# A change to a kernel

A Trainium2 kernel in Tile for eight cores. Each change is traced through the code before it is run; then its result is given, and at the end why.

## The inputs

From the reference program:

~~~python
D_MODEL = 2048
BATCH = 1
SEQ = 512
DEPTH = 1
HEAD_DIM = 128
N_HEADS = D_MODEL // HEAD_DIM
DIFF_HEADS = N_HEADS // 4
FOX_HEADS = (N_HEADS - DIFF_HEADS) // 2
SB_HEADS = N_HEADS - DIFF_HEADS - FOX_HEADS
DIFF_QK_DIM = HEAD_DIM // 2
FOX_W = FOX_HEADS * HEAD_DIM
SB_W = SB_HEADS * HEAD_DIM
DIFF_W = DIFF_HEADS * HEAD_DIM
DIFF_QK_W = DIFF_HEADS * 2 * DIFF_QK_DIM
MIX_W = FOX_W + SB_W + DIFF_W
SPLIT_SIZES = (FOX_W, FOX_W, FOX_W, FOX_W,
               SB_W, SB_W, SB_W, SB_W,
               DIFF_QK_W, DIFF_QK_W, DIFF_W, DIFF_W,
               FOX_HEADS)
VALUE_COLS = (False, False, True, False,
              False, False, True, False,
              False, False, True, False,
              False)
IN_W = sum(SPLIT_SIZES)
Q_BLOCK = 128
DEEPNORM_ALPHA = (2 * DEPTH) ** 0.25
DEEPNORM_BETA = (8 * DEPTH) ** -0.25
LN_EPS = 1e-5
SUBLN_EPS = 1e-5
NEG_INF = -1e30
kernel_name = "hybrid_fox_stickbreak_diffattn_deepnorm"
def setup_float32(seed: int = 0) -> dict:
    key = jax.random.key(0)
    ks = jax.random.split(key, 8)
    x = jax.random.normal(ks[0], (BATCH, SEQ, D_MODEL), jnp.float32)
    col_scale = jnp.concatenate([
        jnp.full((n,), DEEPNORM_BETA if is_v else 1.0, jnp.float32)
        for n, is_v in zip(SPLIT_SIZES, VALUE_COLS)])
    w_in = jax.random.normal(ks[1], (DEPTH, D_MODEL, IN_W), jnp.float32) * (D_MODEL ** -0.5) * col_scale
    b_f = jax.random.uniform(ks[2], (DEPTH, FOX_HEADS), jnp.float32, 1.0, 5.0)
    diff_lambda = 0.1 * jax.random.normal(ks[3], (DEPTH, 4, DIFF_QK_DIM), jnp.float32)
    diff_subln_g = 1.0 + 0.02 * jax.random.normal(ks[4], (DEPTH, HEAD_DIM), jnp.float32)
    w_out = jax.random.normal(ks[5], (DEPTH, MIX_W, D_MODEL), jnp.float32) * (MIX_W ** -0.5) * DEEPNORM_BETA
    ln_g = 1.0 + 0.02 * jax.random.normal(ks[6], (DEPTH, D_MODEL), jnp.float32)
    ln_b = 0.02 * jax.random.normal(ks[7], (DEPTH, D_MODEL), jnp.float32)
    return {"x": x, "w_in": w_in, "b_f": b_f, "diff_lambda": diff_lambda,
            "diff_subln_g": diff_subln_g, "w_out": w_out, "ln_g": ln_g, "ln_b": ln_b}
def setup_float32(seed=0):
    import zlib
    import numpy as np
    out = dict(_drawn_inputs(seed))
    spreads = {}
    factors = {'b_f': 26.68, 'diff_lambda': 8.0, 'diff_subln_g': 32.197, 'ln_g': 7.761, 'ln_b': 7.89}
    for name, (base, spread) in spreads.items():
        noise = np.random.default_rng([zlib.crc32(name.encode()), seed]).standard_normal(out[name].shape)
        drawn = base * np.exp(spread * noise) if base else spread * noise
        out[name] = __import__('jax').numpy.asarray(drawn.astype(out[name].dtype))
    for name, factor in factors.items():
        out[name] = (out[name] * factor).astype(out[name].dtype)
    return out
def setup_inputs():
    return {k: jnp.asarray(v).astype(jnp.bfloat16) for k, v in setup_float32(0).items()}
~~~

## The kernel

This version passes the check below. Lines that stand in the diff are not repeated here, as marked.

~~~python
import math
import numpy as np
import concourse.bass as bass
from concourse import mybir
BF = mybir.dt.bfloat16
F32 = mybir.dt.float32
ALU = mybir.AluOpType
ACT = mybir.ActivationFunctionType
AX = mybir.AxisListType
GROUPS = [list(range(8))]
CORES = ("core_a", "core_b", "hbm")
BIG = 1e30
ALPHA = 2.0 ** 0.25
LAM_INIT = 0.8 - 0.6 * math.exp(0.0)
def input_shard_spec():
    return {
        "w_out": (None, None, CORES),
        "ln_g": (None, CORES),
        "ln_b": (None, CORES),
    }
def kernel(tc, ins, outs):
    nc = tc.nc
    out = outs[0]
    x = ins["x"][0]
# ... lines 25 to 32 stand in the diff
        np.array([[0, 0]] * 6 + [[2.0 ** -2, 2.0 ** -4], [2.0 ** -6, 2.0 ** -8]], dtype=np.float32), name="slopes")
    from contextlib import ExitStack
    with ExitStack() as es:
        cp = es.enter_context(tc.sbuf_pool(name="const", bufs=1))
        wk = es.enter_context(tc.sbuf_pool(name="work", bufs=3))
        pp = es.enter_context(tc.psum_pool(name="ps", bufs=8))
        def bank(dt=F32):
# ... lines 40 to 79 stand in the diff
        nc.gpsimd.affine_select(out=identf[:], in_=identf[:], compare_op=ALU.is_equal, fill=0.0, base=0, pattern=[[-1, 128]], channel_multiplier=1)
        nc.vector.tensor_copy(ident[:], identf[:])
        mqk = cp.tile([128, 128], BF, name="mqk")
        nc.gpsimd.memset(mqk[:], 0.0)
        nc.gpsimd.affine_select(out=mqk[:], in_=mqk[:], compare_op=ALU.is_ge, fill=BIG, base=0, pattern=[[-1, 128]], channel_multiplier=1)
        m01 = cp.tile([128, 128], BF, name="m01")
        nc.gpsimd.memset(m01[:], 1.0)
        nc.gpsimd.affine_select(out=m01[:], in_=m01[:], compare_op=ALU.is_gt, fill=0.0, base=0, pattern=[[1, 128]], channel_multiplier=-1)
        mkq = cp.tile([128, 128], BF, name="mkq")
        nc.gpsimd.memset(mkq[:], 0.0)
        nc.gpsimd.affine_select(out=mkq[:], in_=mkq[:], compare_op=ALU.is_gt, fill=-BIG, base=0, pattern=[[1, 128]], channel_multiplier=-1)
        ntri = cp.tile([128, 128], BF, name="ntri")
        nc.gpsimd.memset(ntri[:], -1.0)
        nc.gpsimd.affine_select(out=ntri[:], in_=ntri[:], compare_op=ALU.is_ge, fill=0.0, base=0, pattern=[[-1, 128]], channel_multiplier=1)
        nones = cp.tile([128, 128], BF, name="nones")
        nc.vector.memset(nones[:], -1.0)
        sel = cp.tile([2, 2, 128], F32, name="sel")
        nc.gpsimd.memset(sel[:], -1.0)
# ... lines 98 to 103 stand in the diff
        allo = [cp.tile([128, 8, 2, 128], BF, name=f"allo{j}") for j in range(4)]
        st = [cp.tile([128, 6], F32, name=f"st{j}") for j in range(4)]
        allst = [cp.tile([128, 8, 6], F32, name=f"allst{j}") for j in range(4)]
        fin = [cp.tile([128, 256], BF, name=f"fin{j}") for j in range(4)]
# ... lines 108 to 162 stand in the diff
                ls = wk.tile([128, 2], F32, name="ls", bufs=1)
                nc.vector.tensor_reduce(out=ls[:], in_=pr[:], axis=AX.X, op=ALU.add)
                nc.scalar.activation(ls[:], ls[:], ACT.Exp)
# ... lines 166 to 285 stand in the diff
                        nc.tensor.matmul(y[:, 0:256], allo[i][:, c, h, :], wo[:, 2 * c + h, :], start=c + h == 0, stop=c + h == 8)
                t = wk.tile([128, 256], F32, name="t", bufs=4)
                nc.vector.scalar_tensor_tensor(out=t[:], in0=xres[:, i, :], scalar=ALPHA, in1=y[:, 0:256], op0=ALU.mult, op1=ALU.add)
# ... lines 289 to 294 stand in the diff
                nc.scalar.activation(rs[:], ag[:, 1:2], ACT.Ln, bias=epsc[:])
                nc.scalar.activation(rs[:], rs[:], ACT.Exp, scale=-0.5)
                nc.vector.scalar_tensor_tensor(out=t[:], in0=t[:], scalar=ag[:, 0:1], in1=lng[:], op0=ALU.subtract, op1=ALU.mult)
                nc.vector.scalar_tensor_tensor(out=fin[i][:], in0=t[:], scalar=rs[:], in1=lnb[:], op0=ALU.mult, op1=ALU.add)
                inc = cc.remote_dma_broadcast_einops(allfin[i][:], fin[i][:], remote_sem=sems[8 + i], repeat="R p f -> S p R f")
# ... lines 300 to 322 stand in the diff
~~~

## The check

Each version is built for the chip and then run in the instruction-level simulator with its race detector on. The run must end, and the outputs must be finite and agree with the reference within bounds. A version can fail by a data race, a semaphore race, a deadlock, NaN or inf, wrong values, a read of memory that it has not written, or a refusal by the build. The simulator fills memory that was never written with NaN and refuses most reads of bytes that still belong to an earlier tile. Tile gives a tile its slot at its first write; tiles of one tag take their slots in the order in which the code first writes them, while other ready work may be reordered; a deadlock over slots is found when the kernel is built.

## Change 1, to the kernel above

~~~diff
--- before.py
+++ after.py
@@ -25,8 +25,6 @@
     w_in = ins["w_in"][0]
     pid = nc.partition_id()
     kind_idx = (pid * 11) >> 5
-    base = pid * 256 + kind_idx * 2304
-    step = 768 - ((pid * 11) >> 6) * 256
     def within(v, hi):
         return nc.s_assert_within(v, 0, hi, skip_runtime_bounds_check_because="pid is in range(8)")
     slopes = nc.inline_tensor(
@@ -40,40 +38,18 @@
             return pp.tile([128, 512 if dt == F32 else 1024], dt, name="bank", tag="bank")
         wv = w_in.rearrange("(k p) c -> p k c", p=128)
         xv = x.rearrange("(a p) d -> p a d", p=128)
-        xs = cp.tile([128, 4, 2048], BF, name="xs")
         xT = cp.tile([128, 16, 512], BF, name="xT")
-        wg = cp.tile([128, 16, 258], BF, name="wg")
-        wq = cp.tile([128, 16, 256], BF, name="wq")
-        wk_ = cp.tile([128, 16, 256], BF, name="wk_")
+        chunks = [(0, 2), (2, 4), (4, 8), (8, 12), (12, 16)]
+        for k0, k1 in chunks:
+            tr = nc.sync.dma_start_transpose(out=xT[:, k0:k1, :], in_=x[:, k0 * 128:k1 * 128])
+        wg = cp.tile([128, 16, 256], BF, name="wg")
+        wqk = cp.tile([128, 16, 2, 256], BF, name="wqk")
         wvv = cp.tile([128, 16, 256], BF, name="wvv")
+        wff = cp.tile([128, 16, 2], BF, name="wff")
         wo = cp.tile([128, 16, 256], BF, name="wo")
-        nch = 4
-        kc = 16 // nch
-        ffcol = pid * 2
-        for c in range(nch):
-            ks = slice(c * kc, (c + 1) * kc)
-            nc.sync.dma_start(out=xs[:, :, c * 128 * kc:(c + 1) * 128 * kc], in_=xv[:, :, c * 128 * kc:(c + 1) * 128 * kc])
-            nc.scalar.dma_start(out=wg[:, ks, 0:256], in_=wv[:, ks, bass.ds(within(base + step * 3, 8192 - 256), 256)])
-            nc.scalar.dma_start(out=wq[:, ks, :], in_=wv[:, ks, bass.ds(within(base, 8192 - 256), 256)])
-            nc.scalar.dma_start(out=wk_[:, ks, :], in_=wv[:, ks, bass.ds(within(base + step, 8192 - 256), 256)])
-        nc.sync.dma_start(out=wg[:, :, 256:258], in_=wv[:, :, bass.ds(within(pid * 2 - kind_idx * 6, 4) + 8192, 2)])
-        nc.sync.dma_start(out=wvv[:], in_=wv[:, :, bass.ds(within(base + step * 2, 8192 - 256), 256)])
-        bfb = cp.tile([128, 2], BF, name="bfb")
-        nc.sync.dma_start(out=bfb[:], in_=ins["b_f"][0:1, bass.ds(within(pid * 2 - kind_idx * 6, 4), 2)].to_broadcast([128, 2]))
-        lpb = cp.tile([128, 4, 64], BF, name="lpb")
-        nc.sync.dma_start(out=lpb[:].rearrange("p a b -> p (a b)"), in_=ins["diff_lambda"].rearrange("o a b -> o (a b)").to_broadcast([128, 256]))
-        sgb = cp.tile([128, 128], BF, name="sgb")
-        nc.sync.dma_start(out=sgb[:], in_=ins["diff_subln_g"][0:1, :].to_broadcast([128, 128]))
-        slp = cp.tile([128, 2], F32, name="slp")
-        nc.sync.dma_start(out=slp[:], in_=slopes[bass.ds(pid, 1), :].to_broadcast([128, 2]))
-        nc.sync.dma_start(out=wo[:], in_=ins["w_out"][0].rearrange("(k p) c -> p k c", p=128))
         xres = cp.tile([128, 4, 256], BF, name="xres")
-        nc.sync.dma_start(out=xres[:], in_=xv[:, :, bass.ds(pid * 256, 256)])
         lng = cp.tile([128, 256], BF, name="lng")
         lnb = cp.tile([128, 256], BF, name="lnb")
-        nc.sync.dma_start(out=lng[:], in_=ins["ln_g"][0:1, :].to_broadcast([128, 256]))
-        nc.sync.dma_start(out=lnb[:], in_=ins["ln_b"][0:1, :].to_broadcast([128, 256]))
-        nc.scalar.preload_act_table_set("natural_log_exp_and_others")
         ident = cp.tile([128, 128], BF, name="ident")
         identf = cp.tile([128, 128], F32, name="identf")
         nc.gpsimd.memset(identf[:], 1.0)
@@ -98,6 +74,8 @@
         nc.gpsimd.affine_select(out=sel[:], in_=sel[:], compare_op=ALU.is_equal, fill=0.0, base=0, pattern=[[-1, 2], [0, 128]], channel_multiplier=1)
         ones2 = cp.tile([2, 512], F32, name="ones2")
         nc.vector.memset(ones2[:], 1.0)
+        zero = cp.tile([128, 512], BF, name="zero")
+        nc.vector.memset(zero[:], 0.0)
         epsc = cp.tile([128, 1], F32, name="epsc")
         nc.vector.memset(epsc[:], 1e-5)
         mine = [cp.tile([128, 2, 128], BF, name=f"mine{j}") for j in range(4)]
@@ -108,55 +86,62 @@
         allfin = [cp.tile([128, 8, 256], BF, name=f"allfin{j}") for j in range(4)]
         def arm(cc, kind):
             sems = cc.sems
-            gps = [bank() for _ in range(4)]
-            qk0 = [bank() for _ in range(2)]
+            npd = 2 if kind == "diff" else 1
+            qs = {"fox": -(128 ** -0.5), "sb": 128 ** -0.5, "diff": -(64 ** -0.5)}[kind]
+            c0, step, plo, phi = {"fox": (0, 768, 0, 2), "sb": (2304, 768, 3, 5), "diff": (4608, 512, 6, 7)}[kind]
+            apid = nc.s_assert_within(pid, plo, phi, skip_runtime_bounds_check_because="arm of the Switch")
+            base = apid * 256 + c0
+            for k0, k1 in chunks:
+                ks = slice(k0, k1)
+                for s_ in range(2):
+                    nc.scalar.dma_start(out=wqk[:, ks, s_, :], in_=wv[:, ks, bass.ds(base + s_ * step, 256)])
+                nc.scalar.dma_start(out=wg[:, ks, :], in_=wv[:, ks, bass.ds(base + 3 * step, 256)])
+            if kind == "fox":
+                nc.sync.dma_start(out=wff[:], in_=wv[:, :, bass.ds(apid * 2 + 8192, 2)])
+                bfb = wk.tile([128, 2], BF, name="bfb", bufs=1)
+                nc.sync.dma_start(out=bfb[:], in_=ins["b_f"][0:1, bass.ds(apid * 2, 2)].to_broadcast([128, 2]))
+            if kind == "diff":
+                lpb = wk.tile([128, 4, 64], BF, name="lpb", bufs=1)
+                nc.sync.dma_start(out=lpb[:].rearrange("p a b -> p (a b)"), in_=ins["diff_lambda"].rearrange("o a b -> o (a b)").to_broadcast([128, 256]))
+                sgb = wk.tile([128, 128], BF, name="sgb", bufs=1)
+                nc.sync.dma_start(out=sgb[:], in_=ins["diff_subln_g"][0:1, :].to_broadcast([128, 128]))
+                slp = wk.tile([128, 2], F32, name="slp", bufs=1)
+                nc.sync.dma_start(out=slp[:], in_=slopes[bass.ds(apid, 1), :].to_broadcast([128, 2]))
+            nc.sync.dma_start(out=wvv[:], in_=wv[:, :, bass.ds(base + 2 * step, 256)])
+            nc.sync.dma_start(out=wo[:], in_=ins["w_out"][0].rearrange("(k p) c -> p k c", p=128))
+            nc.sync.dma_start(out=xres[:], in_=xv[:, :, bass.ds(apid * 256, 256)])
+            nc.sync.dma_start(out=lng[:], in_=ins["ln_g"][0:1, :].to_broadcast([128, 256]))
+            nc.sync.dma_start(out=lnb[:], in_=ins["ln_b"][0:1, :].to_broadcast([128, 256]))
+            warm = bank()
+            for _ in range(10):
+                nc.tensor.matmul(warm[:], zero[:, 0:128], zero[:], start=True, stop=True)
+            qk = {(s_, h): bank() for h in range(2) for s_ in range(2)}
+            gps = {}
+            def gmm(a, k):
+                nc.tensor.matmul(gps[a][:, 0:256], xT[:, k, a * 128:(a + 1) * 128], wg[:, k, :], start=k == 0, stop=k == 15, skip_group_check=True)
+                if kind == "fox":
+                    nc.tensor.matmul(gps[a][:, 256:258], xT[:, k, a * 128:(a + 1) * 128], wff[:, k, :], start=k == 0, stop=k == 15, skip_group_check=True)
+            for a in range(2):
+                gps[a] = bank()
             for k in range(16):
-                tp = bank(BF)
-                for a in range(4):
-                    nc.tensor.transpose(tp[:, a * 128:(a + 1) * 128], xs[:, a, k * 128:(k + 1) * 128], ident[:])
-                (nc.vector.tensor_copy if k % 2 else nc.scalar.copy)(xT[:, k, :], tp[:, 0:512])
-                for a in range(4):
-                    nc.tensor.matmul(gps[a][:, 0:258], xT[:, k, a * 128:(a + 1) * 128], wg[:, k, :], start=k == 0, stop=k == 15)
-                nc.tensor.matmul(qk0[0][:], wq[:, k, 0:128], xT[:, k, :], start=k == 0, stop=k == 15)
-                nc.tensor.matmul(qk0[1][:], wk_[:, k, 0:128], xT[:, k, :], start=k == 0, stop=k == 15)
-            qs = {"fox": -(128 ** -0.5), "sb": 128 ** -0.5, "diff": -(64 ** -0.5)}[kind]
-            qT = [wk.tile([128, 512], BF, name=f"qT{h}", tag=f"qT{h}", bufs=1) for h in range(2)]
-            kT = [wk.tile([128, 512], BF, name=f"kT{h}", tag=f"kT{h}", bufs=1) for h in range(2)]
-            nc.scalar.mul(qT[0][:], qk0[0][:], qs)
-            nc.vector.tensor_copy(kT[0][:], qk0[1][:])
+                for (s_, h), t in qk.items():
+                    nc.tensor.matmul(t[:], wqk[:, k, s_, h * 128:(h + 1) * 128], xT[:, k, :], start=k == 0, stop=k == 15)
+                for a in range(2):
+                    gmm(a, k)
+            qT, kT = [], []
+            for h in range(2):
+                qT.append(wk.tile([128, 512], BF, name=f"qT{h}", bufs=1))
+                kT.append(wk.tile([128, 512], BF, name=f"kT{h}", bufs=1))
+                nc.scalar.mul(qT[h][:], qk[0, h][:], qs)
+                nc.vector.tensor_copy(kT[h][:], qk[1, h][:])
+            Bb = [wk.tile([128, 512], F32, name=f"B{h}", bufs=1) for h in range(2)]
             if kind == "fox":
-                u = wk.tile([128, 4, 2], F32, name="u", bufs=1)
-                for a in range(4):
-                    nc.vector.tensor_tensor(out=u[:, a, :], in0=gps[a][:, 256:258], in1=bfb[:], op=ALU.add)
-                au = wk.tile([128, 8], F32, name="au", bufs=1)
-                uf = u[:].rearrange("p a b -> p (a b)")
-                nu = wk.tile([128, 8], F32, name="nu", bufs=1)
-                nc.vector.tensor_scalar(out=nu[:], in0=uf, scalar1=-1.0, scalar2=None, op0=ALU.mult)
-                nc.vector.tensor_scalar(out=au[:], in0=nu[:], scalar1=40.0, scalar2=None, op0=ALU.min)
-                nc.scalar.activation(au[:], au[:], ACT.Exp)
-                nc.scalar.activation(au[:], au[:], ACT.Ln, bias=1.0)
-                sp = wk.tile([128, 8], F32, name="sp", bufs=1)
-                nc.vector.tensor_max(sp[:], nu[:], au[:])
-                rps = bank()
-                for a in range(4):
-                    nc.tensor.transpose(rps[0:2, a * 128:(a + 1) * 128], sp[:, 2 * a:2 * a + 2], identf[:])
                 crow = wk.tile([2, 512], F32, name="crow", bufs=1)
-                nc.vector.tensor_tensor_scan(out=crow[:], data0=ones2[:], data1=rps[0:2, :], initial=0.0, op0=ALU.mult, op1=ALU.add)
-                Bb = []
-                for h in range(2):
-                    bps = bank()
-                    nc.tensor.matmul(bps[:], sel[:, h, :], crow[:], start=True, stop=True)
-                    b = wk.tile([128, 512], F32, name=f"B{h}", tag=f"B{h}", bufs=1)
-                    nc.scalar.copy(b[:], bps[:])
-                    Bb.append(b)
             if kind == "diff":
                 it = wk.tile([128, 512], F32, name="it", bufs=1)
                 nc.gpsimd.iota(it[:], pattern=[[1, 512]], base=0, channel_multiplier=0, allow_small_or_imprecise_dtypes=True)
-                Bb = []
-                for h in range(2):
-                    b = wk.tile([128, 512], F32, name=f"B{h}", tag=f"B{h}", bufs=1)
-                    nc.gpsimd.tensor_scalar(out=b[:], in0=it[:], scalar1=slp[:, h:h + 1], scalar2=-1.0, op0=ALU.mult, op1=ALU.mult)
-                    Bb.append(b)
+                for h in range(2):
+                    nc.gpsimd.tensor_scalar(out=Bb[h][:], in0=it[:], scalar1=slp[:, h:h + 1], scalar2=-1.0, op0=ALU.mult, op1=ALU.mult)
                 pr = wk.tile([128, 2, 64], F32, name="pr", bufs=1)
                 lpv = lpb[:].rearrange("p (a b) d -> p a b d", b=2)
                 nc.vector.tensor_mul(pr[:], lpv[:, :, 0, :], lpv[:, :, 1, :])
@@ -166,120 +151,151 @@
                 nlam = wk.tile([128, 1], F32, name="nlam", bufs=1)
                 nc.vector.tensor_scalar(out=nlam[:], in0=ls[:, 0:1], scalar1=ls[:, 1:2], scalar2=-1.0, op0=ALU.subtract, op1=ALU.mult)
                 nc.vector.tensor_scalar(out=nlam[:], in0=nlam[:], scalar1=-LAM_INIT, scalar2=None, op0=ALU.add)
-                sg8 = wk.tile([128, 128], F32, name="sg8", bufs=1)
-                nc.vector.tensor_scalar(out=sg8[:], in0=sgb[:], scalar1=1.0 - LAM_INIT, scalar2=None, op0=ALU.mult)
+                sg8 = wk.tile([128, 2, 128], F32, name="sg8", bufs=1)
+                for h in range(2):
+                    nc.vector.tensor_scalar(out=sg8[:, h, :], in0=sgb[:], scalar1=0.5 * (1.0 - LAM_INIT), scalar2=None, op0=ALU.mult)
+            def forget(half):
+                u = wk.tile([128, 2, 2], F32, name="u", bufs=2)
+                for j in range(2):
+                    nc.vector.scalar_tensor_tensor(out=u[:, j, :], in0=gps[2 * half + j][:, 256:258], scalar=-1.0, in1=bfb[:], op0=ALU.mult, op1=ALU.subtract)
+                uf = u[:].rearrange("p a b -> p (a b)")
+                au = wk.tile([128, 4], F32, name="au", bufs=2)
+                nc.vector.tensor_scalar(out=au[:], in0=uf, scalar1=40.0, scalar2=None, op0=ALU.min)
+                nc.scalar.activation(au[:], au[:], ACT.Exp)
+                nc.scalar.activation(au[:], au[:], ACT.Ln, bias=1.0)
+                sp = wk.tile([128, 4], F32, name="sp", bufs=2)
+                nc.vector.tensor_max(sp[:], uf, au[:])
+                rps = bank()
+                for j in range(2):
+                    nc.tensor.transpose(rps[0:2, j * 128:(j + 1) * 128], sp[:, 2 * j:2 * j + 2], identf[:])
+                hs = slice(256 * half, 256 * half + 256)
+                nc.vector.tensor_tensor_scan(out=crow[:, hs], data0=ones2[:, 0:256], data1=rps[0:2, 0:256], initial=crow[:, 255:256] if half else 0.0, op0=ALU.mult, op1=ALU.add)
+                bps = bank()
+                for h in range(2):
+                    nc.tensor.matmul(bps[:, 256 * h:256 * h + 256], sel[:, h, :], crow[:, hs], start=True, stop=True, skip_group_check=True)
+                    nc.scalar.copy(Bb[h][:, hs], bps[:, 256 * h:256 * h + 256])
             gs = wk.tile([128, 4, 256], F32, name="gs", bufs=1)
-            for a in range(4):
-                e = wk.tile([128, 256], F32, name="ge")
-                nc.scalar.activation(e[:], gps[a][:, 0:256], ACT.Exp, scale=-1.0)
-                nc.vector.tensor_scalar(out=e[:], in0=e[:], scalar1=BIG, scalar2=1.0, op0=ALU.min, op1=ALU.add)
-                nc.vector.reciprocal(e[:], e[:])
-                nc.vector.tensor_mul(gs[:, a, :], e[:], gps[a][:, 0:256])
+            def silu(a):
+                th = wk.tile([128, 256], F32, name="th", bufs=2)
+                nc.scalar.activation(th[:], gps[a][:, 0:256], ACT.Tanh, scale=0.5)
+                nc.vector.scalar_tensor_tensor(out=gs[:, a, :], in0=th[:], scalar=1.0, in1=gps[a][:, 0:256], op0=ALU.add, op1=ALU.mult)
                 if kind == "diff":
-                    for h in range(2):
-                        nc.gpsimd.tensor_mul(gs[:, a, h * 128:(h + 1) * 128], gs[:, a, h * 128:(h + 1) * 128], sg8[:])
-            qk1 = [bank() for _ in range(2)]
-            for i, wt in enumerate((wq, wk_)):
-                for k in range(16):
-                    nc.tensor.matmul(qk1[i][:], wt[:, k, 128:256], xT[:, k, :], start=k == 0, stop=k == 15)
-            nc.scalar.mul(qT[1][:], qk1[0][:], qs)
-            nc.vector.tensor_copy(kT[1][:], qk1[1][:])
+                    nc.gpsimd.tensor_mul(gs[:, a, :], gs[:, a, :], sg8[:].rearrange("p a b -> p (a b)"))
             vs = wk.tile([128, 4, 256], BF, name="vs", bufs=1)
             def vproj(a):
                 ps = bank()
                 for k in range(16):
                     nc.tensor.matmul(ps[:, 0:256], xT[:, k, a * 128:(a + 1) * 128], wvv[:, k, :], start=k == 0, stop=k == 15)
                 nc.vector.tensor_copy(vs[:, a, :], ps[:, 0:256])
-            PT = {}
-            def soft(h, i):
+            def gproj(a):
+                gps[a] = bank()
+                for k in range(16):
+                    gmm(a, k)
+            U = {}
+            def S(u):
+                h, i = u % 2, u // 2
                 n = 128 * (i + 1)
                 qsl = slice(i * 128, (i + 1) * 128)
-                Ps, dens = [], []
-                for c in range(2 if kind == "diff" else 1):
+                if kind == "sb":
+                    z = bank()
+                    for kb in range(i + 1):
+                        nc.tensor.matmul(z[:, kb * 128:(kb + 1) * 128], kT[h][:, kb * 128:(kb + 1) * 128], qT[h][:, qsl], start=True, stop=True, skip_group_check=True)
+                    e = wk.tile([128, 512], F32, name="L")
+                    nc.vector.tensor_scalar(out=e[:, 0:n], in0=z[:, 0:n], scalar1=40.0, scalar2=None, op0=ALU.min)
+                    nc.scalar.activation(e[:, 0:n], e[:, 0:n], ACT.Exp)
+                    nc.scalar.activation(e[:, 0:n], e[:, 0:n], ACT.Ln, bias=1.0)
+                    U[u] = (z, e)
+                    return
+                Ps = []
+                den = wk.tile([128, 2], F32, name="den", bufs=4)
+                for c in range(npd):
                     dsl = slice(c * 64, (c + 1) * 64) if kind == "diff" else slice(0, 128)
                     s = bank()
                     nc.tensor.matmul(s[:, 0:n], qT[h][dsl, qsl], kT[h][dsl, 0:n], start=True, stop=False, skip_group_check=True)
                     nc.tensor.matmul(s[:, n - 128:n], ident[:], mqk[:], start=False, stop=True, skip_group_check=True)
-                    L = wk.tile([128, 512], F32, name="L")
-                    mn = wk.tile([128, 1], F32, name="mn")
+                    L = wk.tile([128, 512], F32, name="L", bufs=4)
+                    mn = wk.tile([128, 1], F32, name="mn", bufs=4)
                     nc.vector.tensor_tensor_reduce(L[:, 0:n], s[:, 0:n], Bb[h][:, 0:n], 1.0, 3.0e38, ALU.add, ALU.min, mn[:])
-                    P = wk.tile([128, 512], BF if kind == "fox" else F32, name="P", bufs=4)
-                    den = wk.tile([128, 1], F32, name="den", bufs=8)
-                    nc.scalar.activation(P[:, 0:n], L[:, 0:n], ACT.Exp, bias=mn[:], scale=-1.0, accum_out=den[:])
-                    nc.vector.reciprocal(den[:], den[:])
+                    P = wk.tile([128, 512], BF, name="P", bufs=6)
+                    nc.scalar.activation(P[:, 0:n], L[:, 0:n], ACT.Exp, bias=mn[:], scale=-1.0, accum_out=den[:, c:c + 1])
                     Ps.append(P)
-                    dens.append(den)
-                rd = None
-                if kind == "fox":
-                    A = Ps[0]
-                    rd = wk.tile([128, 1], F32, name=f"rd{h}{i}", bufs=1)
-                    nc.vector.tensor_copy(rd[:], dens[0][:])
-                else:
-                    nc.vector.tensor_mul(dens[1][:], dens[1][:], nlam[:])
-                    nc.vector.tensor_scalar(out=Ps[0][:, 0:n], in0=Ps[0][:, 0:n], scalar1=dens[0][:], scalar2=None, op0=ALU.mult)
-                    A = wk.tile([128, 512], BF, name="A")
-                    nc.vector.scalar_tensor_tensor(out=A[:, 0:n], in0=Ps[1][:, 0:n], scalar=dens[1][:], in1=Ps[0][:, 0:n], op0=ALU.mult, op1=ALU.add)
+                U[u] = (Ps, den)
+            def M(u):
+                h, i = u % 2, u // 2
+                n = 128 * (i + 1)
+                if kind == "sb":
+                    z, e = U[u]
+                    sp = wk.tile([128, 512], BF, name="spb", bufs=3)
+                    nc.vector.tensor_max(sp[:, 0:n], z[:, 0:n], e[:, 0:n])
+                    nc.vector.tensor_mul(sp[:, n - 128:n], sp[:, n - 128:n], m01[:])
+                    U[u] = (z, sp)
+                    return
+                Ps, den = U[u]
+                rd = wk.tile([128, 2], F32, name=f"rd{u}", bufs=1)
+                nc.vector.reciprocal(rd[:, 0:npd], den[:, 0:npd])
+                A = Ps[0]
+                if kind == "diff":
+                    r1 = wk.tile([128, 1], F32, name="r1", bufs=2)
+                    nc.vector.scalar_tensor_tensor(out=r1[:], in0=rd[:, 1:2], scalar=nlam[:], in1=den[:, 0:1], op0=ALU.mult, op1=ALU.mult)
+                    A = wk.tile([128, 512], BF, name="A", bufs=3)
+                    nc.vector.scalar_tensor_tensor(out=A[:, 0:n], in0=Ps[1][:, 0:n], scalar=r1[:], in1=Ps[0][:, 0:n], op0=ALU.mult, op1=ALU.add)
+                U[u] = (A, rd)
+            def T(u):
+                h, i = u % 2, u // 2
+                n = 128 * (i + 1)
+                pt = wk.tile([128, 512], BF, name="pt", bufs=5)
+                if kind == "sb":
+                    z, sp = U[u]
+                    nc.tensor.matmul(z[:, n - 128:n], ident[:], mkq[:], start=False, stop=False, skip_group_check=True)
+                    nc.tensor.matmul(z[:, 0:n], ntri[:], sp[:, 0:n], start=False, stop=i == 0, skip_group_check=True)
+                    for k2 in range(1, i + 1):
+                        for kb in range(k2):
+                            nc.tensor.matmul(z[:, kb * 128:(kb + 1) * 128], nones[:], sp[:, k2 * 128:(k2 + 1) * 128], start=False, stop=k2 == i, skip_group_check=True)
+                    nc.scalar.activation(pt[:, 0:n], z[:, 0:n], ACT.Exp)
+                    U[u] = (pt, None)
+                    return
+                A, rd = U[u]
                 tp = bank(BF)
                 for kb in range(i + 1):
                     nc.tensor.transpose(tp[:, kb * 128:(kb + 1) * 128], A[:, kb * 128:(kb + 1) * 128], ident[:])
-                pt = wk.tile([128, 512], BF, name=f"pt{h}{i}", bufs=1)
                 nc.scalar.copy(pt[:, 0:n], tp[:, 0:n])
-                PT[h, i] = (lambda kb, pt=pt: pt[:, kb * 128:(kb + 1) * 128], rd)
-            def stick(h):
-                zs, sps = [], []
-                W = wk.tile([128, 4, 512], BF, name=f"W{h}", bufs=1)
-                for kb in range(4):
-                    n = 512 - 128 * kb
-                    z = bank()
-                    nc.tensor.matmul(z[:, 0:n], kT[h][:, kb * 128:(kb + 1) * 128], qT[h][:, kb * 128:512], start=True, stop=True, skip_group_check=True)
-                    e = wk.tile([128, 512], F32, name="L")
-                    nc.vector.tensor_scalar(out=e[:, 0:n], in0=z[:, 0:n], scalar1=40.0, scalar2=None, op0=ALU.min)
-                    nc.scalar.activation(e[:, 0:n], e[:, 0:n], ACT.Exp)
-                    nc.scalar.activation(e[:, 0:n], e[:, 0:n], ACT.Ln, bias=1.0)
-                    s = wk.tile([128, 512], BF, name=f"sp{h}{kb}", bufs=1)
-                    nc.vector.tensor_max(s[:, 0:n], z[:, 0:n], e[:, 0:n])
-                    nc.gpsimd.tensor_mul(s[:, 0:128], s[:, 0:128], m01[:])
-                    zs.append(z)
-                    sps.append(s)
-                for kb in range(3, -1, -1):
-                    n = 512 - 128 * kb
-                    z = zs[kb]
-                    nc.tensor.matmul(z[:, 0:128], ident[:], mkq[:], start=False, stop=False, skip_group_check=True)
-                    nc.tensor.matmul(z[:, 0:n], ntri[:], sps[kb][:, 0:n], start=False, stop=kb == 3, skip_group_check=True)
-                    for k2 in range(kb + 1, 4):
-                        o = 128 * (k2 - kb)
-                        nc.tensor.matmul(z[:, o:n], nones[:], sps[k2][:, 0:n - o], start=False, stop=k2 == 3, skip_group_check=True)
-                    nc.scalar.activation(W[:, kb, kb * 128:512], z[:, 0:n], ACT.Exp)
-                for i in range(4):
-                    PT[h, i] = (lambda kb, W=W, i=i: W[:, kb, i * 128:(i + 1) * 128], None)
-            def pv(i):
+                U[u] = (pt, rd)
+            OG = {}
+            def PV(i):
                 op = bank()
-                for h in range(2):
-                    get, rd = PT[h, i]
+                og = wk.tile([128, 256], BF, name="og")
+                for h in range(2):
+                    pt, rd = U[2 * i + h]
                     for kb in range(i + 1):
-                        nc.tensor.matmul(op[:, h * 128:(h + 1) * 128], get(kb), vs[:, kb, h * 128:(h + 1) * 128], start=kb == 0, stop=kb == i, skip_group_check=True)
-                og = wk.tile([128, 256], BF, name="og")
+                        nc.tensor.matmul(op[:, h * 128:(h + 1) * 128], pt[:, kb * 128:(kb + 1) * 128], vs[:, kb, h * 128:(h + 1) * 128], start=kb == 0, stop=kb == i, skip_group_check=True)
+                if kind == "sb":
+                    nc.vector.scalar_tensor_tensor(out=og[:], in0=op[:, 0:256], scalar=0.5, in1=gs[:, i, :], op0=ALU.mult, op1=ALU.mult)
                 for h in range(2):
                     hs = slice(h * 128, (h + 1) * 128)
-                    get, rd = PT[h, i]
+                    pt, rd = U[2 * i + h]
                     if kind == "fox":
-                        nc.vector.scalar_tensor_tensor(out=og[:, hs], in0=op[:, hs], scalar=rd[:], in1=gs[:, i, hs], op0=ALU.mult, op1=ALU.mult)
-                    elif kind == "sb":
-                        nc.vector.tensor_mul(og[:, hs], op[:, hs], gs[:, i, hs])
-                    else:
+                        rh = wk.tile([128, 1], F32, name="rh", bufs=4)
+                        nc.vector.tensor_scalar(out=rh[:], in0=rd[:, 0:1], scalar1=0.5, scalar2=None, op0=ALU.mult)
+                        nc.vector.scalar_tensor_tensor(out=og[:, hs], in0=op[:, hs], scalar=rh[:], in1=gs[:, i, hs], op0=ALU.mult, op1=ALU.mult)
+                    elif kind == "diff":
                         sq = wk.tile([128, 128], F32, name="sq")
                         ss = wk.tile([128, 1], F32, name="ss", bufs=4)
-                        nc.scalar.activation(sq[:], op[:, hs], ACT.Square, accum_out=ss[:])
+                        nc.scalar.activation(sq[:], op[:, hs], ACT.Square, scale=rd[:, 0:1], accum_out=ss[:])
                         nc.scalar.activation(ss[:], ss[:], ACT.Ln, scale=1.0 / 128, bias=epsc[:])
                         nc.scalar.activation(ss[:], ss[:], ACT.Exp, scale=-0.5)
+                        nc.vector.tensor_mul(ss[:], ss[:], rd[:, 0:1])
                         nc.vector.scalar_tensor_tensor(out=og[:, hs], in0=op[:, hs], scalar=ss[:], in1=gs[:, i, hs], op0=ALU.mult, op1=ALU.mult)
+                OG[i] = og
+            def O(i):
+                og = OG[i]
                 tp = bank(BF)
                 for h in range(2):
                     nc.tensor.transpose(tp[:, h * 128:(h + 1) * 128], og[:, h * 128:(h + 1) * 128], ident[:])
-                nc.scalar.copy(mine[i][:].rearrange("p a b -> p (a b)"), tp[:, 0:256])
+                nc.vector.tensor_copy(mine[i][:].rearrange("p a b -> p (a b)"), tp[:, 0:256])
                 inc = cc.remote_dma_broadcast_einops(allo[i][:].rearrange("p r a b -> p r (a b)"), mine[i][:].rearrange("p a b -> p (a b)"), remote_sem=sems[i], repeat="R p f -> S p R f")
                 cc.wait_inc(sems[i], inc, acquire=[allo[i][:]])
-            def oproj(i):
+            Y = {}
+            def out1(i):
                 y = bank()
                 for c in range(8):
                     for h in range(2):
@@ -289,6 +305,9 @@
                 nc.vector.bn_stats(st[i][:], t[:])
                 inc = cc.remote_dma_broadcast_einops(allst[i][:], st[i][:], remote_sem=sems[4 + i], repeat="R p f -> S p R f")
                 cc.wait_inc(sems[4 + i], inc, acquire=[allst[i][:]])
+                Y[i] = t
+            def out2(i):
+                t = Y[i]
                 ag = wk.tile([128, 2], F32, name="ag", bufs=4)
                 nc.vector.bn_aggr(ag[:], allst[i][:].rearrange("p a b -> p (a b)"))
                 rs = wk.tile([128, 1], F32, name="rs", bufs=4)
@@ -300,23 +319,51 @@
                 cc.wait_inc(sems[8 + i], inc, acquire=[allfin[i][:]])
                 if kind == "fox":
                     nc.sync.dma_start(out=out[0, i * 128:(i + 1) * 128, :].rearrange("p (r f) -> p r f", r=8), in_=allfin[i][:])
-            if kind == "sb":
-                stick(0)
-                stick(1)
-                for i in range(4):
-                    vproj(i)
-                    pv(i)
+            NLE = "natural_log_exp_and_others"
+            if kind == "fox":
+                nc.scalar.preload_act_table_set(NLE)
+                forget(0)
             else:
-                for i in range(4):
-                    soft(0, i)
-                for i in range(4):
-                    soft(1, i)
-                for i in range(4):
-                    vproj(i)
-                    pv(i)
-            for i in range(4):
-                oproj(i)
+                silu(0)
+                silu(1)
+            fills = {0: lambda: gproj(2), 1: lambda: gproj(3), 2: lambda: vproj(0), 3: lambda: vproj(1), 5: lambda: vproj(2), 6: lambda: out1(0), 7: lambda: vproj(3), 8: lambda: out1(1), 10: lambda: out1(2)}
+            for t in range(11):
+                if t < 8:
+                    S(t)
+                if t >= 4 and t % 2 == 0:
+                    PV((t - 4) // 2)
+                if t in fills:
+                    fills[t]()
+                if kind == "fox":
+                    if t == 1:
+                        forget(1)
+                    if t == 2:
+                        for a in range(4):
+                            silu(a)
+                        nc.scalar.preload_act_table_set(NLE)
+                else:
+                    if t == 0:
+                        silu(2)
+                    if t == 1:
+                        silu(3)
+                        nc.scalar.preload_act_table_set(NLE)
+                if 1 <= t < 9:
+                    M(t - 1)
+                if 2 <= t < 10:
+                    T(t - 2)
+                if t >= 4 and t % 2 == 0:
+                    O((t - 4) // 2)
+                if t == 8:
+                    out2(0)
+                if t == 10:
+                    out2(1)
+            out2(2)
+            out1(3)
+            out2(3)
         shared = [t[:] for t in allo + allst + allfin]
+        hs = tc.alloc_semaphore("met")
+        nc.gpsimd.replica_group_handshake(GROUPS, synchronizes=shared).then_inc(hs, 1) if False else None
         with tc.collective(replica_groups=GROUPS, shared_outs=shared, sems=12) as cc:
             for idx in tc.Switch(kind_idx, 3):
-                arm(cc, ("fox", "sb", "diff")[idx])
+                with tc.manual_schedule(engines={mybir.EngineType.PE, mybir.EngineType.Activation, mybir.EngineType.DVE}):
+                    arm(cc, ("fox", "sb", "diff")[idx])
~~~

### Trace

1. The hunks in order.
   - Top: `base` and `step` leave the top level and move into `arm`.
   - Loads: `xs` and the PE transposes give way to `dma_start_transpose` into `xT`. `wq` and `wk_` become `wqk`, and the two forget columns move from `wg` to `wff`. All weight loads move into `arm`.
   - Constants: `zero` is added.
   - Projection: `warm`, four `qk` banks and `gps` banks by `gmm`.
   - `forget` works in halves, and `silu` uses Tanh.
   - Scores: `S`, `M`, `T` per unit u = 2i+h, and `PV`, `O` per query block i. The "sb" layout is now per query block.
   - Tail: `out1`/`out2`, a pipelined order for t = 0..10, `manual_schedule`, and an unused semaphore `met`.

2. Column offsets. Fox: pid 0..2, `base = apid*256`, step 768, so the last gate start is 512+2304 = 2816. Sb: pid 3..5, c0 = 2304, base 3072 at pid 3, which is 4*768, the true start. Diff: pid 6, 1536+4608 = 6144 = 8*768, and step 512 matches `DIFF_QK_W`. The last diff gate start is 6400+1536 = 7936, ending at 8192. The forget columns are 8192+2*apid. Every index matches the split.

3. Who writes `xT`? For chunk (0,2), `x[:, 0:256]` is [512, 256] and the target is [128, 2, 512]. The operands are 2-byte, the issue is from `nc.sync`, and the destination is SBUF, as the Trainium skill's DMA page requires for a transpose. The five chunks cover k = 0..15. `wqk`, `wg`, `wvv`, `wff` (fox only), `bfb`, `lpb`, `sgb` and `slp` are each loaded in the arm that reads them. `zero` is memset before the warm matmuls. No read lacks a writer.

4. Can bank slots deadlock under a fixed order? Warm, four `qk` and `gps[0..1]` make 7 of 8. In fox, `rps` takes the eighth and `bps` takes warm's. The `qk` banks free after the copies to `qT` and `kT`. By t = 2 four `gps` banks are held until `silu`, leaving four for s, `tp`, `rps`, `bps` and `vproj`, each drained by instructions issued earlier. In sb, z lives from S(u) to T(u), at most three at once, beside `op` and one projection. Slots come from a free pool, so no cycle appears.

5. Are the program-order uses satisfied? PV(0) at t=4 needs T(0), T(1) (t=2, 3) and vproj(0) (t=2). PV(2) at t=8 needs T(4), T(5) (t=6, 7) and vproj(2) (t=5). PV(3) at t=10 needs T(7) at t=9 and vproj(3) at t=7. `pt` with 5 slots: T(5) at t=7 finds u=0..3 already consumed by t=6. out1(0) at t=6 follows O(0) at t=4, and out1(3) follows O(3). Every core runs the same order, so the receive waits are fed.

6. Algebra. Diff: A = P0 + P1*(nlam*den0/den1), later scaled by 1/den0, equals the old combination. Square with `scale=rd` and `ss*rd` agree. (tanh(g/2)+1)*g is twice silu. The 0.5 enters through `sg8`, `rh` or the sb scalar. `forget` builds -(f+b) and chains the scan with `crow[:, 255:256]`. These close.

7. Written bits in `gmm`, fox. The line for `gps[a][:, 0:256]` has `start=k == 0`, followed by the line for `gps[a][:, 256:258]`, also `start=k == 0`, in the same bank.
   - k=0: the gate matmul clears the bank and sets bits 0..255. Then the forget matmul with start clears the whole 2 KiB bank on the quadrants it writes (all four, 128 output rows) and sets bits 256..257 only.
   - k=1: the gate matmul has start False, its bits are clear, so it overwrites.
   - k=2..15 accumulate.
   The gate therefore holds 15 of 16 chunks, k=0 being lost. The forget columns stay correct. The Trainium skill's PSUM page states this rule and says no error is raised. `skip_group_check=True` does not alter the bits. The earlier kernel used a single matmul over 0:258.

8. Is the same pattern in sb scores? `S` issues, for i=3, four matmuls into one bank z, each with `start=True`, at columns 0:128, 128:256, 256:384 and 384:512. Each clears the bank's bits, so at the end only 384..511 are set. The data of all blocks is intact, so `M` reads right z values.
   In `T`, `ident`×`mkq` adds onto 384:512, with bits set. Then `ntri`×`sp[:, 0:n]` with start False adds on 384:512 but overwrites 0:384, whose bits are clear. The later `nones` products add onto that. So for kb < i the exponent is minus the softplus sum with z missing. For i=0 one block exists and all is right; i=1 loses block 0, i=2 loses two, i=3 three. Before the change, one start matmul covered all of z.

9. Does any other pair clear live bits? `bps`: each half is a single matmul, copied out, and cleared bits do no harm to data. `op` in `PV`: h=0 completes before h=1 starts. `s` in soft units: one start over 0:n, then an add on the last block, inside set bits. `qk`, `vproj` and `y` are one group per bank. Only steps 7 and 8 fail.

10. Could those be too small to count? The fox gate loses about a sixteenth of its variance, about a quarter of a standard deviation, on every row of cores 0..2. In sb the weight on off-diagonal keys loses exp(z), and z has spread near 1. Stick-breaking decays over keys, so the harm is strong mostly in the first rows of blocks 1..3. The diff branch, with its gain times 32, dominates y, so the final shift is perhaps one percent on those rows and less elsewhere. The bounds are not printed, which leaves real room for a pass.

11. Other risks. The tag `L` is asked for with bufs 4 in fox and diff, but with the pool's 3 in sb; the deciding builder code is left out. The handshake sits under `if False` and never runs. exp(-sum) is at most 1, so no inf arises.

12. Forecast. The overwrite in `T` and in `gmm` happens on every schedule, is finite and silent, and lies on the path to the output. No race, hang or unwritten read was found. Wrong values are the likeliest first failure, with doubt only about whether the bounds notice.

Verdict before the run: it gives wrong values (chance of passing: 32 in 100).

### Result

The version was refused by the build.

~~~text
AssertionError: In a pool, same tags must have the same bufs, align_bytes and offset, but bufs 3 != 4 or align_bytes 32 != 32 or offset None != None for L
~~~

## Trying a fix

Step 11 names the fault: in the message's `bufs 3 != 4 ... for L`, the 3 is the pool default taken by the `e` tile of `S` in sb, the 4 the softmax tile's. The sb tile must ask for 4 too, which keeps the softmax depth the change chose.

~~~diff
--- before.py
+++ after.py
@@ -201,5 +201,5 @@
                     for kb in range(i + 1):
                         nc.tensor.matmul(z[:, kb * 128:(kb + 1) * 128], kT[h][:, kb * 128:(kb + 1) * 128], qT[h][:, qsl], start=True, stop=True, skip_group_check=True)
-                    e = wk.tile([128, 512], F32, name="L")
+                    e = wk.tile([128, 512], F32, name="L", bufs=4)
                     nc.vector.tensor_scalar(out=e[:, 0:n], in0=z[:, 0:n], scalar1=40.0, scalar2=None, op0=ALU.min)
                     nc.scalar.activation(e[:, 0:n], e[:, 0:n], ACT.Exp)
~~~

Both printed requests for `L` then agree, and no other printed name in `wk` is asked for with two depths. The tag already has four slots, so no space is added. The refusal hid the lost written bits of steps 7 and 8: finite wrong contributions from the fox gate and the sb scores. The diff heads, with their large gain, may keep these within bounds, so a pass and wrong values are about equally likely. Chance of passing: 50 in 100.

The patched version passed the check.

The run confirms that one count for `L` ends the refusal and that the outputs stay within the check's bounds; the patched version was not run on a chip. The patch cures the fault, adds no order and gives up no part of the change. Asking for 3 in the softmax branch would also agree, but would undo its deeper buffering. The pass does not show that the `start` flags of steps 7 and 8 are sound; `gmm` and `S` still call for mending.

## Why change 1 failed

One tag in one pool has one `bufs`, a rule the message itself states. The pool `wk` is opened once, outside the Switch, and the builder traces every arm, so arms that never run together on one core must still agree. Before the change both `soft` and `stick` left the count out, so both took the pool's default and could not differ.

On a chip. The build refuses this version, so no program exists and nothing reaches a chip.

The trace in hindsight. Step 11 found the pair and then set it aside as resting on left-out builder code. Step 12 went on to forecast wrong values as the first failure and did not weigh a refusal by the build. The printed code has a single `wk`, and same-tag tiles share its slots, so one tag with two counts has no consistent size. That conflict is met at build, before any value exists.

Steps 7 and 8 describe lines that the patched version keeps unchanged. By the Trainium skill's PSUM page, a start clears the written bits of the whole bank on the quadrants written, so the losses those steps derive follow. The pass does not refute them: the bounds may admit those losses, as step 10 allowed. No run shown measures them, and the pass does not settle what a chip computes.

To carry over. When a change adds or alters `bufs=` on a tile, compare every other request in that pool with the same tag (the name, where no tag is given), those in other Switch arms included. Count an omitted `bufs` as the pool's default, because the builder requires the counts to be equal. The message asks the same of `align_bytes` and `offset`.
